# Order of the PE work inside one trip of the differential-attention phase: attention transposes, scores and head transposes, with the matching event plan

A Trainium2 kernel in raw Bass, reviewed for correctness before it was run.

## The reference

~~~python
import math
import jax, jax.numpy as jnp
from jax import lax
import numpy as np
D_MODEL = 1024
BATCH = 1
SEQ = 1024
DEPTH = 2
MIX_WIDTH = D_MODEL
A_WIDTH = MIX_WIDTH // 2
B_WIDTH = MIX_WIDTH - A_WIDTH
A_HEADS = 4
A_V_HEAD = A_WIDTH // A_HEADS
A_QK_HEAD = A_V_HEAD // 2
B_HEAD = 64
B_Q_HEADS = B_WIDTH // B_HEAD
B_KV_HEADS = 2
B_REP = B_Q_HEADS // B_KV_HEADS
GRID_W = 64
ROPE_THETA = 10000.0
NUM_BUCKETS = 32
MAX_DISTANCE = 128
Q_BLOCK = 128
EPS = 1e-6
SPLIT_SIZES = [A_WIDTH, A_WIDTH, A_WIDTH, A_WIDTH,
               B_WIDTH, B_KV_HEADS * B_HEAD, B_KV_HEADS * B_HEAD, B_WIDTH]
IN_COLS = sum(SPLIT_SIZES)
SPLIT_POINTS = [int(v) for v in np.cumsum(SPLIT_SIZES)[:-1]]
def rms_norm(x, g):
    xf = x.astype(jnp.float32)
    y = xf * lax.rsqrt(jnp.mean(xf * xf, axis=-1, keepdims=True) + EPS)
    return (y * g.astype(jnp.float32)).astype(x.dtype)
def t5_bucket(rel):
    nb = NUM_BUCKETS // 2
    max_exact = nb // 2
    n = jnp.abs(rel)
    large = max_exact + (jnp.log(jnp.maximum(n, 1).astype(jnp.float32) / max_exact)
                         / math.log(MAX_DISTANCE / max_exact) * (nb - max_exact)).astype(jnp.int32)
    large = jnp.minimum(large, nb - 1)
    return jnp.where(rel > 0, nb, 0) + jnp.where(n < max_exact, n, large)
def axial_rope_angles(n):
    rows = n // GRID_W
    row = jnp.repeat(jnp.arange(rows, dtype=jnp.float32), GRID_W)
    col = jnp.tile(jnp.arange(GRID_W, dtype=jnp.float32), rows)
    axis_dim = B_HEAD // 2
    inv = ROPE_THETA ** (-jnp.arange(0, axis_dim, 2, dtype=jnp.float32) / axis_dim)
    ang = jnp.concatenate([row[:, None] * inv, col[:, None] * inv], axis=-1)
    return jnp.cos(ang), jnp.sin(ang)
def apply_rope(x, cos, sin):
    xf = x.astype(jnp.float32).reshape(*x.shape[:-1], -1, 2)
    x0, x1 = xf[..., 0], xf[..., 1]
    c = cos[None, :, None, :]
    s = sin[None, :, None, :]
    out = jnp.stack([x0 * c - x1 * s, x0 * s + x1 * c], axis=-1).reshape(x.shape)
    return out.astype(x.dtype)
def diff_attention(q, k, v, lam, rel_bias):
    bn, s_len, h, _, d = q.shape
    dv = v.shape[-1]
    nblk = s_len // Q_BLOCK
    q = q * (d ** -0.5)
    qb = q.reshape(bn, nblk, Q_BLOCK, h, 2, d).transpose(1, 4, 0, 3, 2, 5)
    kt = k.transpose(3, 0, 2, 1, 4)
    vt = v.transpose(0, 2, 1, 3)
    kpos = jnp.arange(s_len, dtype=jnp.int32)
    starts = jnp.arange(nblk, dtype=jnp.int32) * Q_BLOCK
    def block(args):
        qblk, start = args
        qpos = start + jnp.arange(Q_BLOCK, dtype=jnp.int32)
        bias = rel_bias[t5_bucket(kpos[None, :] - qpos[:, None])]
        bias = bias.astype(jnp.float32).transpose(2, 0, 1)
        sc = jnp.einsum('cbhqd,cbhkd->cbhqk', qblk, kt).astype(jnp.float32) + bias
        p = jax.nn.softmax(sc, axis=-1)
        a = p[0] - lam * p[1]
        return jnp.einsum('bhqk,bhkv->bhqv', a.astype(vt.dtype), vt)
    o = lax.map(block, (qb, starts))
    return o.transpose(1, 0, 3, 2, 4).reshape(bn, s_len, h, dv)
def gqa_attention(q, k, v):
    bn, s_len, _, d = q.shape
    nblk = s_len // Q_BLOCK
    q = q * (d ** -0.5)
    qb = q.reshape(bn, nblk, Q_BLOCK, B_KV_HEADS, B_REP, d).transpose(1, 0, 3, 4, 2, 5)
    kt = k.transpose(0, 2, 1, 3)
    vt = v.transpose(0, 2, 1, 3)
    def block(qblk):
        sc = jnp.einsum('bgrqd,bgkd->bgrqk', qblk, kt).astype(jnp.float32)
        p = jax.nn.softmax(sc, axis=-1).astype(vt.dtype)
        return jnp.einsum('bgrqk,bgkd->bgrqd', p, vt)
    o = lax.map(block, qb)
    return o.transpose(1, 0, 4, 2, 3, 5).reshape(bn, s_len, B_Q_HEADS * d)
def first_inputs(seed: int = 0) -> dict:
    key = jax.random.key(seed)
    ks = jax.random.split(key, 10)
    f32 = jnp.float32
    x = jax.random.normal(ks[0], (BATCH, SEQ, D_MODEL), f32)
    rel_bias = 0.5 * jax.random.normal(ks[1], (NUM_BUCKETS, A_HEADS), f32)
    pre_norm_g = 1.0 + 0.05 * jax.random.normal(ks[2], (DEPTH, D_MODEL), f32)
    w_in = jax.random.normal(ks[3], (DEPTH, D_MODEL, IN_COLS), f32) * D_MODEL ** -0.5
    diff_lambda = 0.1 * jax.random.normal(ks[4], (DEPTH, 4, A_QK_HEAD), f32)
    diff_subln_g = 1.0 + 0.05 * jax.random.normal(ks[5], (DEPTH, A_V_HEAD), f32)
    q_norm_g = 1.0 + 0.05 * jax.random.normal(ks[6], (DEPTH, B_HEAD), f32)
    k_norm_g = 1.0 + 0.05 * jax.random.normal(ks[7], (DEPTH, B_HEAD), f32)
    w_out = jax.random.normal(ks[8], (DEPTH, MIX_WIDTH, D_MODEL), f32) * MIX_WIDTH ** -0.5
    post_norm_g = 1.0 + 0.05 * jax.random.normal(ks[9], (DEPTH, D_MODEL), f32)
    return {"x": x, "rel_bias": rel_bias, "pre_norm_g": pre_norm_g, "w_in": w_in,
            "diff_lambda": diff_lambda, "diff_subln_g": diff_subln_g,
            "q_norm_g": q_norm_g, "k_norm_g": k_norm_g, "w_out": w_out,
            "post_norm_g": post_norm_g}
def first_block(x, rel_bias, pre_norm_g, w_in, diff_lambda, diff_subln_g, q_norm_g, k_norm_g,
              w_out, post_norm_g):
    bn, s_len, _ = x.shape
    cos, sin = axial_rope_angles(s_len)
    for l in range(DEPTH):
        h = rms_norm(x, pre_norm_g[l])
        proj = h @ w_in[l]
        aq, ak, av, ag, bq, bk, bv, bg = jnp.split(proj, SPLIT_POINTS, axis=-1)
        lam_init = 0.8 - 0.6 * math.exp(-0.3 * l)
        lp = diff_lambda[l].astype(jnp.float32)
        lam = jnp.exp(jnp.sum(lp[0] * lp[1])) - jnp.exp(jnp.sum(lp[2] * lp[3])) + lam_init
        oa = diff_attention(aq.reshape(bn, s_len, A_HEADS, 2, A_QK_HEAD),
                            ak.reshape(bn, s_len, A_HEADS, 2, A_QK_HEAD),
                            av.reshape(bn, s_len, A_HEADS, A_V_HEAD), lam, rel_bias)
        oa = rms_norm(oa, diff_subln_g[l]) * (1.0 - lam_init)
        ya = oa.reshape(bn, s_len, A_WIDTH) * jax.nn.silu(ag)
        q = apply_rope(rms_norm(bq.reshape(bn, s_len, B_Q_HEADS, B_HEAD), q_norm_g[l]), cos, sin)
        k = apply_rope(rms_norm(bk.reshape(bn, s_len, B_KV_HEADS, B_HEAD), k_norm_g[l]), cos, sin)
        ob = gqa_attention(q, k, bv.reshape(bn, s_len, B_KV_HEADS, B_HEAD))
        yb = ob * jax.nn.silu(bg)
        y = jnp.concatenate([ya, yb], axis=-1) @ w_out[l]
        x = x + rms_norm(y, post_norm_g[l])
    return x
D_MIX = D_MODEL
A_WIDTH_2 = D_MIX // 2
A_GROUPS = 8
A_GDIM = A_WIDTH_2 // A_GROUPS
CHUNK = 128
B_HEADS = 8
HEAD_DIM = (D_MIX - A_WIDTH_2) // B_HEADS
B_WIDTH_2 = B_HEADS * HEAD_DIM
IDX_HEADS = 8
IDX_DIM = HEAD_DIM
TOPK_MAX = 256
LN_EPS = 1e-5
ALPHA = (2.0 * DEPTH) ** 0.25
BETA = (8.0 * DEPTH) ** -0.25
SPLITS = (A_WIDTH_2, A_WIDTH_2, A_WIDTH_2, B_WIDTH_2, HEAD_DIM, HEAD_DIM, B_WIDTH_2,
          IDX_HEADS * IDX_DIM, IDX_DIM, IDX_HEADS)
D_IN = sum(SPLITS)
SPLIT_POINTS_2 = tuple(int(p) for p in np.cumsum(SPLITS)[:-1])
def layer_norm(x, g=None, b=None):
    xf = x.astype(jnp.float32)
    mu = jnp.mean(xf, axis=-1, keepdims=True)
    var = jnp.mean(jnp.square(xf - mu), axis=-1, keepdims=True)
    y = (xf - mu) * lax.rsqrt(var + LN_EPS)
    if g is not None:
        y = y * g.astype(jnp.float32) + b.astype(jnp.float32)
    return y.astype(x.dtype)
def rope_tables(positions):
    inv_freq = ROPE_THETA ** (-jnp.arange(0, HEAD_DIM, 2, dtype=jnp.float32) / HEAD_DIM)
    ang = positions.astype(jnp.float32)[..., None] * inv_freq
    return jnp.cos(ang), jnp.sin(ang)
def apply_rope_2(x, cos, sin):
    x1, x2 = jnp.split(x.astype(jnp.float32), 2, axis=-1)
    return jnp.concatenate([x1 * cos - x2 * sin, x2 * cos + x1 * sin], axis=-1).astype(x.dtype)
def spatial_gating_unit(u, v, g_v, b_v, w_s, b_s):
    bn, s, _ = v.shape
    vn = layer_norm(v, g_v, b_v).reshape(bn, s // CHUNK, CHUNK, A_GROUPS, A_GDIM)
    causal = jnp.tril(jnp.ones((CHUNK, CHUNK), dtype=bool))
    w_m = jnp.where(causal[None], w_s, jnp.zeros_like(w_s))
    mixed = jnp.einsum('gts,bcsgd->bctgd', w_m, vn) + b_s.T[:, :, None]
    return u * mixed.reshape(bn, s, A_WIDTH_2)
def sparse_attention(q, k, v, q_idx, k_idx, w_idx):
    bn, s, _, _ = q.shape
    top = min(TOPK_MAX, s // 4)
    n_blk = s // Q_BLOCK
    key_pos = jnp.arange(s)
    attn_scale = HEAD_DIM ** -0.5
    w_scaled = w_idx * (IDX_HEADS ** -0.5)
    gather = jax.vmap(lambda tab, idx: tab[idx])
    def block(i):
        start = i * Q_BLOCK
        qb = lax.dynamic_slice_in_dim(q, start, Q_BLOCK, axis=1)
        qib = lax.dynamic_slice_in_dim(q_idx, start, Q_BLOCK, axis=1)
        wb = lax.dynamic_slice_in_dim(w_scaled, start, Q_BLOCK, axis=1)
        qpos = start + jnp.arange(Q_BLOCK)
        causal = key_pos[None, :] <= qpos[:, None]
        logits = jnp.einsum('bthd,bsd->bths', qib, k_idx) * (IDX_DIM ** -0.5)
        score = jnp.einsum('bth,bths->bts', wb, jax.nn.relu(logits)).astype(jnp.float32)
        score = jnp.where(causal[None], score, -jnp.inf)
        _, idx = lax.top_k(score, top)
        valid = idx <= qpos[None, :, None]
        k_sel = gather(k, idx)
        v_sel = gather(v, idx)
        sc = jnp.einsum('bthd,btkd->bthk', qb, k_sel).astype(jnp.float32) * attn_scale
        sc = jnp.where(valid[:, :, None, :], sc, -jnp.inf)
        p = jax.nn.softmax(sc, axis=-1).astype(v.dtype)
        return jnp.einsum('bthk,btkd->bthd', p, v_sel)
    out = lax.map(block, jnp.arange(n_blk))
    return out.transpose(1, 0, 2, 3, 4).reshape(bn, s, B_WIDTH_2)
def hybrid_layer(x, cond, cos, sin, w_ada, b_ada, w_in, v_norm_g, v_norm_b,
                 w_spatial, b_spatial, w_out, ln_g, ln_b):
    bn, s, _ = x.shape
    mod = cond @ w_ada + b_ada
    shift, scale, gate = jnp.split(mod, 3, axis=-1)
    h = layer_norm(x) * (1.0 + scale[:, None, :]) + shift[:, None, :]
    proj = h @ w_in
    u, v, z_a, q, k, val, z_b, q_idx, k_idx, w_idx = jnp.split(proj, SPLIT_POINTS_2, axis=-1)
    y_a = jax.nn.silu(z_a) * spatial_gating_unit(u, v, v_norm_g, v_norm_b, w_spatial, b_spatial)
    cq, sq = cos[:, :, None, :], sin[:, :, None, :]
    q = apply_rope_2(q.reshape(bn, s, B_HEADS, HEAD_DIM), cq, sq)
    k = apply_rope_2(k, cos, sin)
    q_idx = apply_rope_2(q_idx.reshape(bn, s, IDX_HEADS, IDX_DIM), cq, sq)
    k_idx = apply_rope_2(k_idx, cos, sin)
    y_b = jax.nn.silu(z_b) * sparse_attention(q, k, val, q_idx, k_idx, w_idx)
    y = jnp.concatenate([y_a, y_b], axis=-1) @ w_out
    return layer_norm(ALPHA * x + gate[:, None, :] * y, ln_g, ln_b)
def second_inputs(seed: int = 0) -> dict:
    key = jax.random.key(seed)
    ks = jax.random.split(key, 14)
    f32 = jnp.float32
    x = jax.random.normal(ks[0], (BATCH, SEQ, D_MODEL), f32)
    c = jax.random.normal(ks[1], (BATCH, D_MODEL), f32)
    offs = jax.random.randint(ks[2], (BATCH, 1), 0, 1024, dtype=jnp.int32)
    positions = (offs + jnp.arange(SEQ, dtype=jnp.int32)[None, :]).astype(jnp.int32)
    w_ada = 0.5 * D_MODEL ** -0.5 * jax.random.normal(ks[3], (DEPTH, D_MODEL, 3 * D_MODEL), f32)
    gate_one = jnp.concatenate([jnp.zeros((2 * D_MODEL,), f32), jnp.ones((D_MODEL,), f32)])
    b_ada = gate_one[None] + 0.02 * jax.random.normal(ks[4], (DEPTH, 3 * D_MODEL), f32)
    w_in = D_MODEL ** -0.5 * jax.random.normal(ks[5], (DEPTH, D_MODEL, D_IN), f32)
    v_norm_g = 1.0 + 0.02 * jax.random.normal(ks[6], (DEPTH, A_WIDTH_2), f32)
    v_norm_b = 0.02 * jax.random.normal(ks[7], (DEPTH, A_WIDTH_2), f32)
    w_spatial = CHUNK ** -0.5 * jax.random.normal(ks[8], (DEPTH, A_GROUPS, CHUNK, CHUNK), f32)
    b_spatial = 1.0 + 0.02 * jax.random.normal(ks[9], (DEPTH, A_GROUPS, CHUNK), f32)
    xavier = math.sqrt(2.0 / (D_MIX + D_MODEL))
    w_out = BETA * xavier * jax.random.normal(ks[10], (DEPTH, D_MIX, D_MODEL), f32)
    ln_g = 1.0 + 0.02 * jax.random.normal(ks[11], (DEPTH, D_MODEL), f32)
    ln_b = 0.02 * jax.random.normal(ks[12], (DEPTH, D_MODEL), f32)
    return {"x": x, "c": c, "positions": positions, "w_ada": w_ada, "b_ada": b_ada,
            "w_in": w_in, "v_norm_g": v_norm_g, "v_norm_b": v_norm_b,
            "w_spatial": w_spatial, "b_spatial": b_spatial, "w_out": w_out,
            "ln_g": ln_g, "ln_b": ln_b}
def second_block(x, c, positions, w_ada, b_ada, w_in, v_norm_g, v_norm_b,
              w_spatial, b_spatial, w_out, ln_g, ln_b):
    cos, sin = rope_tables(positions)
    cond = jax.nn.silu(c)
    for l in range(DEPTH):
        x = hybrid_layer(x, cond, cos, sin, w_ada[l], b_ada[l], w_in[l], v_norm_g[l], v_norm_b[l],
                         w_spatial[l], b_spatial[l], w_out[l], ln_g[l], ln_b[l])
    return x
def setup_inputs(seed=0):
    out = dict(first_inputs(seed))
    for name, value in second_inputs(seed + 1).items():
        if name != "x":
            out[name + "_2"] = value
    return out
def reference(
    x, rel_bias, pre_norm_g, w_in, diff_lambda, diff_subln_g, q_norm_g, k_norm_g, w_out,
    post_norm_g, c_2, positions_2, w_ada_2, b_ada_2, w_in_2, v_norm_g_2, v_norm_b_2,
    w_spatial_2, b_spatial_2, w_out_2, ln_g_2, ln_b_2,
):
    x = first_block(
        x, rel_bias, pre_norm_g, w_in, diff_lambda, diff_subln_g, q_norm_g, k_norm_g, w_out,
        post_norm_g,
    )
    return second_block(
        x, c_2, positions_2, w_ada_2, b_ada_2, w_in_2, v_norm_g_2, v_norm_b_2, w_spatial_2,
        b_spatial_2, w_out_2, ln_g_2, ln_b_2,
    )
_drawn_inputs = setup_inputs
def setup_inputs(seed=0):
    import zlib
    import numpy as np
    out = dict(_drawn_inputs(seed))
    spreads = {}
    factors = {'q_norm_g': 8.0,
     'k_norm_g': 8.0,
     'v_norm_g_2': 31.692,
     'v_norm_b_2': 29.407,
     'b_spatial_2': 8.0}
    for name, (base, spread) in spreads.items():
        noise = np.random.default_rng([zlib.crc32(name.encode()), seed]).standard_normal(out[name].shape)
        drawn = base * np.exp(spread * noise) if base else spread * noise
        out[name] = __import__('jax').numpy.asarray(drawn.astype(out[name].dtype))
    for name, factor in factors.items():
        out[name] = (out[name] * factor).astype(out[name].dtype)
    return out
~~~

## The kernel before

This version passed the check below.

Parts that the change does not touch are left out, as marked.

~~~python
import math
from contextlib import ExitStack
import numpy as np
import concourse.bass as bass
from concourse import mybir
ALU = mybir.AluOpType
ACT = mybir.ActivationFunctionType
F32 = mybir.dt.float32
F32R = mybir.dt.float32r
I32 = mybir.dt.int32
BF16 = mybir.dt.bfloat16
I16 = mybir.dt.int16
U16 = mybir.dt.uint16
AX = mybir.AxisListType.X
P = 128
BANK = 512
D = 1024
S = 1024
T = S // P
K = D // P
HALF = S // BANK
DEPTH = 2
HD = 64
A_HEADS = 4
B_HEADS = 8
NUM_BUCKETS = 32
NREL = 2 * S - 1
EPS = 1e-6
LN_EPS = 1e-5
THETA = 10000.0
TOPK = 256
ALPHA = (2.0 * DEPTH) ** 0.25
MASKED = -1e30
EARLY = 2
_named = {}
def unique(name):
    _named[name] = _named.get(name, 0) + 1
    return name if _named[name] == 1 else f"{name}_{_named[name]}"
class Phase:
# ... lines 40 to 47 left out
    def sem(self, name):
        s = self.nc.alloc_semaphore(unique(name))
# ... lines 50 to 60 left out
    def __exit__(self, *exc):
# ... lines 62 to 64 left out
        if exc[0] is None:
            for s in Phase.stale:
                self.nc.release_semaphore(s)
# ... lines 68 to 72 left out
def clear_stale(nc):
# ... lines 74 to 78 left out
    for s in Phase.stale:
        nc.release_semaphore(s)
# ... lines 81 to 88 left out
def rope_tables():
    rows = S // HD
    row = np.repeat(np.arange(rows, dtype=np.float32), 64)
    col = np.tile(np.arange(64, dtype=np.float32), rows)
# ... lines 93 to 115 left out
def build(nc, a, out):
    with ExitStack() as ctx:
        def sb(name, shape, dt=F32, c=ctx):
            return c.enter_context(nc.sbuf_tensor(unique(name), shape, dt))
        ps = ctx.enter_context(nc.psum_tensor("ps", [P, 8, BANK], F32))
# ... lines 121 to 123 left out
        env = dict(ps=ps, ident=ident, ones_mean=ones_mean, nhalf=nhalf, sb=sb,
                   xcur=nc.dram_tensor("xcur", [S, D], F32, kind="Internal").ap(),
                   bias_rows=nc.dram_tensor("bias_rows", [A_HEADS, 2 * S], F32, kind="Internal"),
                   bias_tiles=nc.dram_tensor("bias_tiles", [A_HEADS * P, 2 * S - P], F32, kind="Internal").ap(),
                   gates=nc.dram_tensor("gates", [2, 8, P, BANK], F32, kind="Internal").ap(),
                   ada_sums=nc.dram_tensor("ada_sums", [DEPTH, P, 3 * D], F32, kind="Internal").ap(),
                   gate_rows=nc.dram_tensor("gate_rows", [DEPTH, P, D], F32, kind="Internal").ap(),
# ... lines 131 to 134 left out
                   bias_ready=nc.alloc_semaphore("bias_ready"))
# ... lines 136 to 149 left out
def opening_phase(nc, a, env, x_from, gain_cols, hh, hl, early):
    TWO_PI = 2 * math.pi
# ... lines 152 to 154 left out
    LIMIT = 3.1415925
    ROUND = 1.5 * 2 ** 23
    H = HD // 2
    Q = T // 2
    with ExitStack() as c:
        def sb(name, shape, dt=F32):
            return c.enter_context(nc.sbuf_tensor(unique(name), shape, dt))
        onehot = sb("onehot", [NUM_BUCKETS, 2 * S])
        relb = sb("relb", [NUM_BUCKETS, A_HEADS])
        rows = sb("rows", [A_HEADS, 2 * S])
        cin = sb("c_in", [P, K])
        cth = sb("c_tanh", [P, K])
# ... lines 167 to 184 left out
        with Phase(nc) as ph:
# ... lines 186 to 228 left out
            def _(act):
# ... lines 230 to 261 left out
                for n in range(4):
                    act.wait_ge(mult, n + 1)
                    nc.scalar.activation(rows[:, n * BANK:(n + 1) * BANK], ps[0:A_HEADS, 4 + n, :],
                                         ACT.Copy).then_inc(copied, 1)
            @ph.block.tensor
            def _(pe):
# ... lines 268 to 278 left out
                for n in range(4):
                    nc.tensor.matmul(ps[0:A_HEADS, 4 + n, :], relb[:, :], onehot[:, n * BANK:(n + 1) * BANK],
                                     start=True, stop=True).then_inc(mult, 1)
            @ph.block.vector
# ... lines 283 to 334 left out
class Early:
    def __init__(self, nc, tile, weights):
        self.weights, self.tile = weights, tile
        self.slots = [(tile[:, i, :], nc.alloc_semaphore(unique("early_in"))) for i in range(EARLY)]
# ... lines 339 to 345 left out
def first_project_phase(nc, a, env, l, hh, hl, bq, bkv, aq, ak, av, cos_sin, qk_gain, early):
    ps = env["ps"]
    R = 4
    BQ, BKV, GATE_A, GATE_B, AV, AQ, AK = range(7)
    columns = [(2048, 512), (2560, 256), (1536, 512), (2816, 512), (1024, 512), (0, 512), (512, 512)]
    G = len(columns)
    C = G * K
    into = {BQ: bq, BKV: bkv, GATE_A: ak, GATE_B: aq, AV: av, AQ: aq, AK: ak}
    gates = (GATE_A, GATE_B)
    NH = B_HEADS + 2
    ADA = [(g, k) for g in range(3 * D // BANK) for k in range(K)]
    ADA_FROM = 4
# ... lines 358 to 361 left out
    SQUARES, POWER = opens(BKV), opens(BKV) + 4
    turns_at = {ch: t for t, ch in enumerate([28, 29, 30, 31, 32, 33, 34, 36])}
    with ExitStack() as c:
        def sb(name, shape, dt=F32):
            return c.enter_context(nc.sbuf_tensor(unique(name), shape, dt))
# ... lines 367 to 388 left out
        with Phase(nc) as ph:
# ... lines 390 to 399 left out
            def _(sp):
# ... lines 401 to 412 left out
                if l == 0:
                    src = env["bias_rows"].ap()
                    shifted = bass.AP(tensor=src.tensor, offset=P - 1, ap=[[2 * S, A_HEADS], [-1, P], [1, 2 * S - P]])
                    sp.dma_start(env["bias_tiles"].rearrange("(h p) m -> h p m", p=P),
                                 shifted).then_inc(env["bias_ready"], 16)
# ... lines 418 to 591 left out
def heads_phase(nc, env, tag, groups, queries, group_of, y_of, bias=None, load=(), ahead=(), gating=()):
    causal = bias is not None
    ps, ident = env["ps"], env["ident"]
    QB, RING, SLOTS, NS = 4, 16, 4, 4
    NP = len(group_of)
    NB, NSB, NG = 2 * T * NP, 4 * NP, len(groups)
    TURN, READ = 8, 13
# ... lines 599 to 625 left out
    START, END = -5, NB + 14
    plan = {g: [] for g in range(START, END + 1)}
    for z, (_, at) in enumerate(stacks):
        plan[at].append(("stack", z, 0))
        plan[at if at < 0 else at + 1].append(("stack", z, 1))
    for n in range(NSB):
        per = tiles(n) // QB
        for j in range(tiles(n)):
            plan[QB * n + TURN + j // per].append(("attn", n, j))
    order = [e for g in range(START, END + 1) for e in plan[g]]
    number = {e: i for i, e in enumerate(order)}
    rank = {e: i for i, e in enumerate([e for e in order if e[0] == "attn"])}
    moved = {e: i + 1 for i, e in enumerate([e for e in order if e[0] == "stack"])}
    last_tile = [number["attn", n, tiles(n) - 1] + 1 for n in range(NSB)]
    last_rank = [rank["attn", n, tiles(n) - 1] + 1 for n in range(NSB)]
    stack_of = {what: z for z, (what, _) in enumerate(stacks)}
    with ExitStack() as c:
        def sb(name, shape, dt=F32):
            return c.enter_context(nc.sbuf_tensor(unique(tag + name), shape, dt))
# ... lines 645 to 677 left out
        with Phase(nc, continued=True) as ph:
# ... lines 679 to 690 left out
            def _(act):
# ... lines 692 to 720 left out
                for i, (keys_of, _) in enumerate(groups):
                    nc.scalar.activation(stg[:, i, :, :].rearrange("p t (two d) -> p t two d", two=2),
                                         keys_of.unsqueeze(2).broadcast_to([P, T, 2, HD]), ACT.Copy).then_inc(staged, 1)
                for g in range(START, END + 1):
                    for e in plan.get(g - 1, []):
                        take(e)
                    n = (g - READ) // QB
# ... lines 728 to 734 left out
            def _(dve):
# ... lines 736 to 766 left out
                if not causal:
                    nc.vector.memset(zero[:, :], 0.0).then_inc(zeroed, 1)
                    dve.wait_ge(zeroed, 1)
                for g in range(START, END + 1):
                    if 0 <= g < NB:
                        shift(g)
                    if 1 <= g <= NB:
                        invert(g - 1)
                    for e in plan.get(g - 1, []):
                        take(e)
                    if 1 <= g <= NG:
# ... lines 778 to 781 left out
            def _(pool):
# ... lines 783 to 793 left out
                def gate(z):
# ... lines 795 to 797 left out
                    nc.gpsimd.tensor_tensor(y, y, total, ALU.mult).then_inc(mixed, 1)
                for g in range(START, END + 1):
                    if 1 <= g <= NB:
                        b = g - 1
# ... lines 802 to 810 left out
            def _(pe):
                def turn(e):
                    i = number[e]
                    if i >= 3:
# ... lines 815 to 818 left out
                            pe.wait_ge(tl_done, rank[before] + 1)
                    if e[0] == "stack":
                        _, z, side = e
                        what, at = stacks[z][0]
                        if what == "k" and side == 0:
                            pe.wait_ge(staged, at + 1)
                        for i in range(QB):
                            t = QB * side + i
                            src = stg[:, at, t, :] if what == "k" else queries(at)[:, t, :]
                            mm = nc.tensor.transpose(ps[:, bank(e), i * P:(i + 1) * P], src, ident[:, :])
                    else:
                        _, n, j = e
                        if j == 0:
                            pe.wait_ge(normed, rows_in(n)[-1] + 1)
                        for i in range(tile_lo(n, j) // P, QB):
                            mm = nc.tensor.transpose(ps[:, bank(e), i * P:(i + 1) * P],
                                                     prob(rows_in(n)[i])[:, j * P:(j + 1) * P], ident[:, :])
                    mm.then_inc(turned, 1)
                def product(e):
                    if e[0] == "stack":
                        return
                    _, n, j = e
                    kk, lo = rank[e], tile_lo(n, j)
                    pe.wait_ge(tl_done, kk + 1)
                    v = vv[:, group_at(n), j, :]
                    if j == 0 and (n == 0 or group_at(n) != group_at(n - 1)):
                        pe.wait_ge(v_lo, group_at(n) + 1)
                    if j == 0 and n >= 1:
                        pe.wait_ge(o_read, 2 * n)
                    nc.tensor.matmul(ps[:, 7, lo:], v, ath[:, kk % SLOTS, lo:], start=(j == 0), stop=False)
                    nc.tensor.matmul(ps[:, 7, lo:], v, atl[:, kk % SLOTS, lo:], start=False,
                                     stop=(j == tiles(n) - 1)).then_inc(pv_done, 1)
                def scores(g):
                    p, qb = divmod(g // 2, T)
                    if qb == 0:
                        pe.wait_ge(stk_lo, moved["stack", stack_of["q", p], 1])
                        pe.wait_ge(stk_lo, moved["stack", stack_of["k", group_of[p]], 1])
                    if g >= 2:
                        pe.wait_ge(shifted, g)
                    tok = slice(qb * P, (qb + 1) * P)
                    q_st, k_st = query_st[:, p % 2, :, :], key_st[:, group_of[p], :, :]
                    kn = keys(g)
                    w = BANK if not causal else kn // 2 if kn > BANK else max(kn, 2 * P)
                    for b in range(2 if kn > BANK else 1):
                        cols = slice(b * w, (b + 1) * w)
                        for i, (qe, ke) in enumerate([(0, 0), (0, 1), (1, 0)]):
                            for m in range(2):
                                rows = slice(m * HD, (m + 1) * HD)
                                mm = nc.tensor.matmul(ps[:, 2 * m + b, 0:w], q_st[rows, qe, tok], k_st[rows, ke, cols],
                                                      start=(i == 0), stop=(i == 2))
                    mm.then_inc(scored, 1)
                for g in range(START, END + 1):
                    for e in plan.get(g - 2, []):
                        product(e)
                    if g % 2 and 0 <= g + 1 < NB:
                        scores(g + 1)
                    for e in plan[g]:
                        turn(e)
        return Seam(ph, pv_done, len(rank), o_read, y_done, NP, mixed, len(gating))
def diff_phase(nc, env, aq, ak, av, gate_tiles, neg_lam, gain, first):
    ps, ident = env["ps"], env["ident"]
    QB, ROWS0, ROWS1, SLOTS, NS, NS0 = 4, 10, 3, 4, 4, 16
    NB, NSB = T * A_HEADS, 2 * A_HEADS
    START, END = -2, NB + 13
    plan = {g: [] for g in range(START, END + 1)}
    for h in range(A_HEADS):
        plan[T * h - 1 if h else START] += [("nat", h, w, e) for w in range(2) for e in range(HALF)]
    for n in range(NSB):
        for j in range(T):
            plan[QB * n + 6 + j // 2].append(("attn", n, j))
    order = [e for g in range(START, END + 1) for e in plan[g]]
    number = {e: i for i, e in enumerate(order)}
    rank = {e: i for i, e in enumerate([e for e in order if e[0] == "attn"])}
    part = {e: i for i, e in enumerate([e for e in order if e[0] == "nat"])}
    def turned_all(n):
        return number["attn", n, T - 1] + 1
    def multiplied_all(n):
        return rank["attn", n, T - 1] + 1
    def due(g, delay):
        n, i = divmod(g - delay, QB)
        return n if i == 0 and 0 <= n < NSB else None
    with ExitStack() as c:
        def sb(name, shape, dt=F32):
            return c.enter_context(nc.sbuf_tensor(unique("a_" + name), shape, dt))
        nat = sb("rows", [P, 2, 2, S], F32R)
        vv = sb("values", [P, 2, 2, T, P], F32R)
        bias_t = sb("bias", [P, 2, 2 * S - P])
        p0 = sb("prob0", [P, ROWS0, S])
        p1 = sb("prob1", [P, ROWS1, S])
        ath = sb("attn_t_hi", [P, SLOTS, BANK], F32R)
        atl = sb("attn_t_lo", [P, SLOTS, BANK], F32R)
        nm = sb("neg_max", [P, NS, 2])
        s0 = sb("sums0", [P, NS0])
        s1 = sb("sums1", [P, NS])
        ratio = sb("ratio", [P, NS])
        osb = sb("o_gained", [P, 2, BANK])
        osq = sb("o_sq", [P, BANK])
        dg = sb("o_diag", [P, BANK])
        sq4 = sb("o_sums_sq", [P, QB])
        var4 = sb("o_var", [P, QB])
        def gate_at(n):
            h, half = divmod(n, 2)
            return ak[:, QB * half:QB * (half + 1), h * P:(h + 1) * P]
        with Phase(nc) as ph:
            (nat_hi, nat_lo, v_hi, v_lo, turned, scored, shifted, exped, inverted, ratio_done, scaled, combined,
             th_done, tl_done, pv_done, o_read, mean_done, sq4_done, var_done, pow_done, diag_done, spread, o_scaled,
             y_done) = [ph.sem("a_" + n) for n in (
                 "nat_hi", "nat_lo", "v_hi", "v_lo", "turned", "scored", "shifted", "exped", "inverted", "ratio_done",
                 "scaled", "combined", "th_done", "tl_done", "pv_done", "o_read", "mean_done", "sq4_done", "var_done",
                 "pow_done", "diag_done", "spread", "o_scaled", "y_done")]
            bias_in, gate_in = ph.sems_of("a_bias_in", 2), ph.sems_of("a_gate_in", A_HEADS)
            def bank(e):
                return 4 + number[e] % 2
            def row0(g):
                return p0[:, g % ROWS0, :]
            def row1(g):
                return p1[:, g % ROWS1, :]
            def scale_of(w):
                return 1.0 if w else HD ** -0.5
            @ph.sync
            def _(sp):
                def bias(h):
                    if h >= 2:
                        sp.wait_ge(shifted, 2 * T * (h - 1))
                    sp.dma_start(bias_t[:, h % 2, :],
                                 env["bias_tiles"][h * P:(h + 1) * P, :]).then_inc(bias_in[h % 2], 16)
                def gate(n):
                    sp.wait_ge(turned, number["nat", n // 2, 1, HALF - 1] + 1)
                    sp.dma_start(gate_at(n), gate_tiles[n].rearrange("p (t c) -> p t c", c=P)).then_inc(gate_in[n // 2], 16)
                if first:
                    sp.wait_ge(env["bias_ready"], 16)
                for what, i in ((bias, 0), (bias, 1), (gate, 0), (gate, 1), (bias, 2), (gate, 2), (gate, 3), (bias, 3)):
                    what(i)
                for n in range(4, NSB):
                    gate(n)
            @ph.block.scalar
            def _(act):
                def take(e):
                    act.wait_ge(turned, number[e] + 1)
                    if e[0] == "nat":
                        _, h, w, half = e
                        if h >= 1:
                            act.wait_ge(scored, T * h)
                        nc.scalar.activation(nat[:, w, 0, half * BANK:(half + 1) * BANK], ps[:, bank(e), :], ACT.Copy,
                                             scale=scale_of(w)).then_inc(nat_hi, 1)
                        return
# ... lines 965 to 976 left out
                def exponents(g):
                    for m, row, out in ((0, row0(g), s0[:, g % NS0:g % NS0 + 1]),
# ... lines 979 to 984 left out
                        nc.scalar.activation(row, row, ACT.Exp, bias=nm[:, g % NS, m:m + 1], scale=-1.0,
                                             accum_out=out).then_inc(exped, 1)
                for g in range(START, END + 1):
                    for e in plan.get(g - 1, []):
                        take(e)
                    if due(g, 11) is not None:
# ... lines 991 to 993 left out
                    h, i = divmod(g, T)
                    if i == 3 and 0 <= h < A_HEADS:
                        if h >= 2:
                            act.wait_ge(pv_done, multiplied_all(2 * (h - 2) + 1))
                        nc.scalar.activation(vv[:, h % 2, 0, :, :], av[:, :, h * P:(h + 1) * P], ACT.Copy).then_inc(v_hi, 1)
            @ph.block.vector
            def _(dve):
                def take(e):
                    if e[0] == "nat":
                        _, h, w, half = e
                        cols = slice(half * BANK, (half + 1) * BANK)
                        dve.wait_ge(nat_hi, part[e] + 1)
                        nc.vector.scalar_tensor_tensor(nat[:, w, 1, cols], ps[:, bank(e), :], scale_of(w),
                                                       nat[:, w, 0, cols].bitcast(F32), ALU.mult,
                                                       ALU.subtract).then_inc(nat_lo, 1)
                        return
# ... lines 1010 to 1049 left out
                def scale_out(n):
                    dve.wait_ge(spread, n + 1)
                    nc.vector.tensor_tensor(osb[:, n % 2, :], osb[:, n % 2, :], ps[:, 7, :],
                                            ALU.mult).then_inc(o_scaled, 1)
                for g in range(START, END + 3):
                    if 2 <= g < NB + 2:
                        weigh(g - 2)
                    for e in plan.get(g - 1, []):
                        take(e)
                    if due(g, 13) is not None:
# ... lines 1060 to 1064 left out
                    h, i = divmod(g, T)
                    if i == 4 and 0 <= h < A_HEADS:
                        dve.wait_ge(v_hi, h + 1)
                        nc.vector.tensor_tensor(vv[:, h % 2, 1, :, :], av[:, :, h * P:(h + 1) * P],
                                                vv[:, h % 2, 0, :, :].bitcast(F32), ALU.subtract).then_inc(v_lo, 1)
            @ph.block.gpsimd
            def _(pool):
# ... lines 1072 to 1088 left out
                def gate(n):
# ... lines 1090 to 1093 left out
                    nc.gpsimd.tensor_tensor(y, osb[:, n % 2, :].rearrange("p (t c) -> p t c", c=P),
                                            gate_at(n), ALU.mult).then_inc(y_done, 1)
                for g in range(START, END + 3):
                    if 2 <= g < NB + 2:
                        combine(g - 2)
# ... lines 1099 to 1103 left out
            def _(pe):
                def turn(e):
                    i = number[e]
                    if i >= 2:
                        before = order[i - 2]
                        if before[0] == "nat":
                            pe.wait_ge(nat_lo, part[before] + 1)
                        else:
                            pe.wait_ge(tl_done, rank[before] + 1)
                    if e[0] == "nat":
                        _, h, w, half = e
                        for i in range(QB):
                            mm = nc.tensor.transpose(ps[:, bank(e), i * P:(i + 1) * P],
                                                     (ak if w else aq)[:, QB * half + i, h * P:(h + 1) * P], ident[:, :])
                    else:
                        _, n, j = e
                        if j == 0:
                            pe.wait_ge(combined, QB * (n + 1))
                        for i in range(QB):
                            mm = nc.tensor.transpose(ps[:, bank(e), i * P:(i + 1) * P],
                                                     p0[:, (QB * n + i) % ROWS0, j * P:(j + 1) * P], ident[:, :])
                    mm.then_inc(turned, 1)
                def product(e):
                    if e[0] == "nat":
                        return
                    _, n, j = e
                    kk, h = rank[e], n // 2
                    pe.wait_ge(tl_done, kk + 1)
                    if n % 2 == 0 and j == 0:
                        pe.wait_ge(v_lo, h + 1)
                    if j == 0 and n >= 1:
                        pe.wait_ge(o_read, 2 * n)
                    v_h, v_l = vv[:, h % 2, 0, j, :], vv[:, h % 2, 1, j, :]
                    p_h, p_l = ath[:, kk % SLOTS, :], atl[:, kk % SLOTS, :]
                    nc.tensor.matmul(ps[:, 6, :], v_h, p_h, start=(j == 0), stop=False)
                    nc.tensor.matmul(ps[:, 6, :], v_h, p_l, start=False, stop=False)
                    nc.tensor.matmul(ps[:, 6, :], v_l, p_h, start=False, stop=(j == T - 1)).then_inc(pv_done, 1)
                def scores(g):
                    h, qb = divmod(g, T)
                    if qb == 0:
                        pe.wait_ge(nat_lo, 4 * (h + 1))
                    if g >= 1:
                        pe.wait_ge(shifted, 2 * g)
                    q_cols = slice(qb * P, (qb + 1) * P)
                    for e in range(HALF):
                        k_cols = slice(e * BANK, (e + 1) * BANK)
                        for i, (q, k) in enumerate([(0, 0), (0, 1), (1, 0)]):
                            for m in range(2):
                                rows = slice(m * HD, (m + 1) * HD)
                                mm = nc.tensor.matmul(ps[:, 2 * m + e, :], nat[rows, 0, q, q_cols],
                                                      nat[rows, 1, k, k_cols], start=(i == 0), stop=(i == 2))
                    mm.then_inc(scored, 1)
                def mean(n):
                    pe.wait_ge(o_read, 2 * n + 2)
                    if n >= 1:
                        pe.wait_ge(o_scaled, n)
                    for i in range(QB):
                        mm = nc.tensor.matmul(ps[:, 7, i:i + 1], osq[:, i * P:(i + 1) * P], env["ones_mean"][:, 0:1],
                                              start=True, stop=True)
                    mm.then_inc(mean_done, 1)
                def widen(n):
                    pe.wait_ge(diag_done, n + 1)
                    nc.tensor.matmul(ps[:, 7, :], env["ones_mean"][:, :], dg[:, :], start=True,
                                     stop=True).then_inc(spread, 1)
                for g in range(START, END + 3):
                    for e in plan.get(g - 2, []):
                        product(e)
                    if 0 <= g < NB:
                        scores(g)
                    if due(g, 12) is not None:
                        mean(due(g, 12))
                    if due(g, 14) is not None:
                        widen(due(g, 14))
                    for e in plan.get(g, []):
                        turn(e)
def closing_phase(nc, a, env, source, w_out, x_from, x_to, hh, hl, late, free, post, following, opened, early, mod, seam):
    ps, ident = env["ps"], env["ident"]
    rms = post[0] == "rms"
    centred = following is not None and following[2]
    R, FIRST = 3, 3
    DVE_FULL = K // 2 if rms else 0
    raw, full, rows_of = free[0:R], free[R], free[R + 1:R + len(post)]
    O = len(opened)
    xt, yt, nt = late[0:4], late[4:6], late[6:8]
    with ExitStack() as c:
        def sb(name, shape, dt=F32):
            return c.enter_context(nc.sbuf_tensor(unique(name), shape, dt))
        wh = sb("o_w_hi", [P, K, D], F32R)
        wl = sb("o_w_lo", [P, K, D], F32R)
        ss = sb("o_ss", [P, 2, T])
        st = sb("o_st", [P, 2, 2, 2, 6])
        mv = sb("o_mv", [P, 2, T, 2])
        rstd = sb("o_rstd", [P, 2, T])
        nb = sb("o_shift", [P, 2, T])
        emits = {s: [] for s in range(T + 4)}
        if following is not None:
            for t in range(T):
                emits[t + 2].append(t)
        with Phase(nc, joins=seam.ph) as ph:
            w_in, x_in, stored = ph.sems_of("w_in", R), ph.sems_of("x_in", 4), ph.sems_of("stored", 4)
            (rows_in, src_hi, src_lo, w_hi, w_lo, prod_done, freed, x_new, normed, rows_done, turned, full_act,
             full_dve, out_hi, out_lo, own) = [ph.sem(n) for n in (
                 "rows_in", "src_hi", "src_lo", "w_hi", "w_lo", "prod_done", "freed", "x_new", "normed", "rows_done",
                 "turned", "full_act", "full_dve", "out_hi", "out_lo", "own")]
            squared, var_done, root, shifted = [ph.sems_of(n, 2) for n in ("squared", "var_done", "root", "shifted")]
            part_in, mod_bias, mod_sum, mod_taken, gate_out = [ph.sem(n) for n in (
                "part_in", "mod_bias", "mod_sum", "mod_taken", "gate_out")]
            def tokens(t):
                return slice(t * P, (t + 1) * P)
            def raw_of(k):
                return opened[k][0] if k < O else raw[(k - O) % R]
            def pair(t):
                return ps[:, 2 * (t % 3):2 * (t % 3) + 2, :].rearrange("p b n -> p (b n)")
            def by_tile(chunk):
                return chunk.rearrange("p (t c) -> p t c", c=P)
            def stat(row, e, t):
                return row[:, e, t:t + 1]
            @ph.sync
            def _(sp):
                sp.wait_ge(seam.pv_done, seam.products)
                for k in range(O, K):
                    if k >= O + R:
                        sp.wait_ge(w_lo, k - R + 1)
                    sp.dma_start(raw_of(k), w_out(k)).then_inc(w_in[(k - O) % R], 16)
                    if k == O + R - 1:
                        for line, src in zip(rows_of, post[1:]):
                            sp.dma_start(line, src).then_inc(rows_in, 16)
                        if mod is not None:
                            sp.dma_start(full, row(a["b_ada_2"][mod, 2 * D:])).then_inc(mod_bias, 16)
                if mod is not None:
                    sp.wait_ge(w_lo, K)
                    for i in range(R):
                        sp.dma_start(raw[i], env["ada_sums"][mod, :, i * D:(i + 1) * D]).then_inc(part_in, 16)
                sp.wait_ge(src_lo, K)
                for t in range(4):
                    sp.dma_start(xt[t], x_from[tokens(t), :]).then_inc(x_in[t], 16)
                if early is not None:
                    for ch, (tile, sem) in enumerate(early.slots):
                        sp.dma_start(tile, early.weights(ch)).then_inc(sem, 16)
                for t in range(T):
# ... lines 1244 to 1446 left out
            def _(pe):
                def multiply(t, ks):
                    for k in ks:
# ... lines 1450 to 1457 left out
                        if k == K - 1:
                            mm.then_inc(prod_done, 1)
                def turn(t):
                    if following is None:
                        return
# ... lines 1463 to 1486 left out
                for t in range(FIRST, T):
# ... lines 1488 to 1493 left out
                    if t == 4:
                        turn(1)
                    multiply(t, range(K // 2, K))
                    turn({3: 0, 4: 2, 5: 3, 6: 4, 7: 5}[t])
                turn(6)
                turn(7)
def rows_of_1024(*tensors):
    out = []
# ... lines 1502 to 1507 left out
def both_halves(nc, c):
    hh = c.enter_context(nc.sbuf_tensor(unique("hh"), [P, K, S], F32R, side="right"))
    hl = c.enter_context(nc.sbuf_tensor(unique("hl"), [P, K, S], F32R, side="right"))
    return hh, hl
def early_chunks(nc, a, c, name, l, c0):
    tile = c.enter_context(nc.sbuf_tensor(unique("w_early"), [P, EARLY, BANK], F32, side="right"))
    return Early(nc, tile, lambda ch: a[name][l, ch * P:(ch + 1) * P, c0:c0 + BANK])
def opening_rows(nc, c, w_out):
    tile = c.enter_context(nc.sbuf_tensor(unique("o_raw"), [P, 2, D], F32, side="right"))
    return [(tile[:, i, :], w_out(i), nc.alloc_semaphore(unique("opened"))) for i in range(2)]
def first_layer(nc, a, env, l, hs, hh, hl, early, x_from, x_to):
    following = ExitStack()
    with ExitStack() as outer:
        def sb(name, shape, dt=F32, c=outer):
            return c.enter_context(nc.sbuf_tensor(unique(name), shape, dt))
# ... lines 1523 to 1525 left out
        with ExitStack() as qs:
# ... lines 1527 to 1530 left out
            hs.close()
            diff_phase(nc, env, aq, ak, av, [env["gates"][0, n] for n in range(2 * A_HEADS)],
                       env["neg_lam"][:, l:l + 1], env["g_sub"][:, l:l + 1], l == 0)
        y_b = sb("y_b", [P, 4, S])
# ... lines 1535 to 1559 left out
def index_project_phase(nc, a, env, l, hh, hl, q_idx, kv, k_wide, v, v_mean, v_var, early):
    ps = env["ps"]
    R = 4
    Q_IDX, V, KEYS = range(3)
# ... lines 1564 to 1566 left out
    G = len(columns)
    C = G * K
# ... lines 1569 to 1572 left out
    with ExitStack() as c:
        def sb(name, shape, dt=F32):
            return c.enter_context(nc.sbuf_tensor(unique(name), shape, dt))
# ... lines 1576 to 1697 left out
def select_project_phase(nc, a, env, l, hh, hl, q, kv, v, v_mean, v_rstd, bs, y, masks, mask_at, early):
    ps, rope2 = env["ps"], env["rope2"]
    R = 3
    Q, GATE_B, GATE_A, U = range(4)
    columns = [1536, 2176, 1024, 0]
    G = len(columns)
    C = G * K
    FIRST, BITS, HALF_RANGE = TOPK // P, 16, 1 << 16
    BY_DVE, BY_ACT = [7, 3, 4, 2], [5, 6]
    ORDER = BY_DVE + BY_ACT
    def opens(g):
        return K * (g + 1) + R - 1
    ROPE_AT, TANH_B, TANH_A = opens(Q) + 1, opens(GATE_B) + 1, opens(GATE_A) + 1
# ... lines 1711 to 1716 left out
    with ExitStack() as c:
        def sb(name, shape, dt=F32):
            return c.enter_context(nc.sbuf_tensor(unique(name), shape, dt))
# ... lines 1720 to 1746 left out
        with Phase(nc) as ph:
# ... lines 1748 to 1774 left out
            def _(act):
# ... lines 1776 to 1807 left out
                for ch in range(C):
# ... lines 1809 to 1815 left out
                    for g in range(G - 1):
                        if ch == opens(g):
                            empty(g)
                    for u in tanh_at.get(ch, []):
                        bend(u)
                    while found < 2 * BITS and found < (ch if ch <= BITS else BITS + 1.25 * (ch - BITS - 2)):
# ... lines 1822 to 1837 left out
            def _(dve):
# ... lines 1839 to 1843 left out
                def after(n):
                    dve.wait_ge(own, n)
                spare_free, turn = [0, 0], [0]
                def count(qb, against, values, op):
                    z = turn[0] % 2
                    turn[0] += 1
                    if spare_free[z]:
                        after(spare_free[z])
# ... lines 1852 to 1934 left out
            def _(pool):
# ... lines 1936 to 1969 left out
                for ch in range(C):
# ... lines 1971 to 1981 left out
                    if 0 <= ch - ROPE_AT < T:
                        rotate_queries(ch - ROPE_AT)
                    for u in tanh_at.get(ch, []):
                        apply_gate(u)
                mask_weights()
# ... lines 1987 to 2018 left out
def index_phase(nc, env, q_idx, k_idx, q_st, masks, mask_at, early):
    ps, ident = env["ps"], env["ident"]
    FIRST = TOPK // P
    LOW = -3.0e38
    NP = B_HEADS // 2
    with ExitStack() as c:
        def sb(name, shape, dt=F32):
            return c.enter_context(nc.sbuf_tensor(unique(name), shape, dt))
        RL = 3
# ... lines 2028 to 2121 left out
def second_layer(nc, a, env, l, hs, hh, hl, early, x_to):
    following = ExitStack()
    with ExitStack() as outer:
        def sb(name, shape, dt=F32, c=outer):
            return c.enter_context(nc.sbuf_tensor(unique(name), shape, dt))
# ... lines 2127 to 2173 left out
_INS = ["x", "rel_bias", "pre_norm_g", "w_in", "diff_lambda", "diff_subln_g", "q_norm_g", "k_norm_g", "w_out",
        "post_norm_g", "c_2", "positions_2", "w_ada_2", "b_ada_2", "w_in_2", "v_norm_g_2", "v_norm_b_2",
        "w_spatial_2", "b_spatial_2", "w_out_2", "ln_g_2", "ln_b_2"]
_CONSTS = {"onehot": bucket_onehot, "cos_sin": rope_tables, "layer_constants": layer_constants,
           "inv_freq": inv_freq}
_LAYOUT = {"w_spatial_2": lambda v: v.transpose(0, 3, 1, 2),
# ... lines 2180 to 2184 left out
_MORE = {"b_ada_cols": "b_ada_2"}
_LAYOUT["b_ada_cols"] = lambda v: v[:, :2 * D].reshape(DEPTH, 2 * K, P).transpose(2, 0, 1)
def kernel(**inputs):
# ... lines 2188 to 2195 left out
    for name in _INS + list(_CONSTS) + list(_MORE):
        v = _CONSTS[name]() if name in _CONSTS else inputs[_MORE.get(name, name)]
        v = _np.ascontiguousarray(v)
        if name in _LAYOUT:
            v = _np.ascontiguousarray(_LAYOUT[name](v))
        arrays[f"in_{name}"] = v
        args[name] = nc.dram_tensor(f"in_{name}", v.shape, _mybir.dt.from_np(v.dtype), kind="ExternalInput").ap()
    out = nc.dram_tensor("out", (S, D), F32, kind="ExternalOutput").ap()
# ... lines 2204 to 2207 left out
~~~

## The change

The change reorders TensorE's work in each trip of `diff_phase`. The transposes of finished attention rows are issued right after the products and ahead of the next score matmuls, so that ACT and DVE can start splitting them earlier. The transposes that bring in the next head's Q and K stay at the end of the trip. The plan lists attention events before head events, so the numbering, the two-bank ring and the consumers' order follow the new issue order.

~~~diff
--- before.py
+++ after.py
@@ -880,13 +880,13 @@
     QB, ROWS0, ROWS1, SLOTS, NS, NS0 = 4, 10, 3, 4, 4, 16
     NB, NSB = T * A_HEADS, 2 * A_HEADS
     START, END = -2, NB + 13
     plan = {g: [] for g in range(START, END + 1)}
-    for h in range(A_HEADS):
-        plan[T * h - 1 if h else START] += [("nat", h, w, e) for w in range(2) for e in range(HALF)]
     for n in range(NSB):
         for j in range(T):
             plan[QB * n + 6 + j // 2].append(("attn", n, j))
+    for h in range(A_HEADS):
+        plan[T * h - 1 if h else START] += [("nat", h, w, e) for w in range(2) for e in range(HALF)]
     order = [e for g in range(START, END + 1) for e in plan[g]]
     number = {e: i for i, e in enumerate(order)}
     rank = {e: i for i, e in enumerate([e for e in order if e[0] == "attn"])}
     part = {e: i for i, e in enumerate([e for e in order if e[0] == "nat"])}
@@ -1167,16 +1167,20 @@
                                      stop=True).then_inc(spread, 1)
                 for g in range(START, END + 3):
                     for e in plan.get(g - 2, []):
                         product(e)
+                    for e in plan.get(g, []):
+                        if e[0] == "attn":
+                            turn(e)
                     if 0 <= g < NB:
                         scores(g)
                     if due(g, 12) is not None:
                         mean(due(g, 12))
                     if due(g, 14) is not None:
                         widen(due(g, 14))
                     for e in plan.get(g, []):
-                        turn(e)
+                        if e[0] == "nat":
+                            turn(e)
 def closing_phase(nc, a, env, source, w_out, x_from, x_to, hh, hl, late, free, post, following, opened, early, mod, seam):
     ps, ident = env["ps"], env["ident"]
     rms = post[0] == "rms"
     centred = following is not None and following[2]
~~~

## The check

The check is the build for the chip, then a run in the instruction-level simulator with its race detector on. The run must end, and the outputs must be finite and agree with the reference within bounds. The ways it can end:

A. it passes
B. a data race: two accesses to the same memory (SBUF, PSUM or DRAM) that nothing orders, a PSUM bank conflict among them
C. a semaphore race: a wait that different increments can meet, or an increment or clear that is not ordered with a wait and can change what the wait sees
D. deadlock or hang: instructions wait on each other for ever, whether the build finds the cycle, the simulator stops, or the run times out
E. NaN or inf turns up in an output or on the way
F. wrong values: finite, but they differ from the reference by more than the check allows
G. a read of memory that was never written or still holds another tile's data, or an access out of bounds
H. the build refuses the kernel: no space, an operand or instruction that the hardware rules do not allow, or a check of the builder such as low-precision accumulation
I. the chip stops the program with an error

## The review, before the run

The main risks are that the event numbers no longer match PE issue order, and that a PE wait moved ahead of `scores(g)` now depends on it.

**Numbering.** `order` flattens `plan[g]`, and `number` drives `bank(e)`, the `turned` thresholds and the `order[i - 2]` wait. Attention entries are now appended first and head entries second. PE runs two passes over `plan[g]`, `attn` then `nat`, with only non-turn work between them. Issue order therefore equals `number`. ACT and DVE walk the same list through `plan.get(g - 1, [])`. `rank` and `part` each keep their own order.

**Banks 4 and 5.** `bank(e) = 4 + number[e] % 2`, and each turn waits for DVE's take of `order[i - 2]`, the previous user of that bank. DVE reads last: its head take waits on `nat_hi`, and PE waits on `nat_lo` or `tl_done`. No write can overtake a reader.

**Deadlock, the doubtful place.** Attention events fall at 4n+6+j//2, so trips 6 to 37 have exactly two each. Head events fall at -2, 7, 15 and 23, four each. Two attention turns reach back only to the last two events of an earlier trip. Those are taken in ACT and DVE trip g, ahead of ACT's exponents and DVE's shift for g. Reaching that point needs `shifted` for g-1, hence `scores(g-1)`, which PE issued one trip earlier. Nothing waits on `scores(g)`.

Trip 7:
- Attention (0,2) and (0,3) wait on trip 6's events, taken in trip 7.
- `scores(7)` follows.
- The first two head turns now wait for `tl_done` of the trip-7 attention events, and the next two for `nat_lo`. All are taken in trip 8, after exponents and shift of row 7, which need `scores(7)`. That is already issued, because the head pass stayed behind `scores`. If all six turns had moved up, this would be a cycle.

Trip 8:
- Attention (0,4) and (0,5) wait for `nat_lo` 7 and 8.
- ACT's head take needs `scored` 8, met by `scores(0..7)`.
- `scores(8)` then needs `nat_lo` 8, already met.
- Trips 15/16 and 23/24 repeat the pattern.

**`combined`.** At j == 0, trip 4n+6, PE waits for 4(n+1) increments before `scores(4n+6)`. Pool issues `combine(4n+3)` first in trip 4n+5, and DVE issues `weigh(4n+3)` first in its trip 4n+5. The rows need scores only up to 4n+4 by program order. There is one trip of slack.

**`ath`/`atl` slots.** With SLOTS = 4 and two events per trip, a take of events planned at g reuses slots whose products PE issues first in trip g. Those products still precede the turns. Example: ranks 18 and 19 (trip 15) reuse the slots of 14 and 15 (planned at 13, multiplied in trip 15).

**`p0` ring.** `turned_all(n)` sits in trip 4n+9, so row 4n+10 can be written from trip 4n+10. The turns only move earlier. The waiting code is among the omitted lines, but its threshold comes from `number`.

**`nat` reuse.** ACT waits explicitly on `scored >= T * h`, so nothing depends on `turned` implying `scored`. DVE's low part follows `nat_hi`.

**Gate loads into `ak`.** SP waits `turned` for `number["nat", n // 2, 1, HALF - 1] + 1`, recomputed. It still means that head's K transposes are complete.

**Banks 6 and 7.** Product order is unchanged. `mean` and `widen` keep their relative place and their `o_read`, `o_scaled` and `diag_done` waits. Their inputs come from earlier trips (11 to 12, 13 to 14).

**Counts.** Each event is turned exactly once: 64 attention and 16 head, 80 increments of `turned`. `scored` remains one per row, 32. Trips beyond 45 give empty lists.

**Numerics and layout.** No operand, shape, dtype or start/stop flag changes.

The place that deserves the least trust is the `combined` wait ahead of `scores`, because the bodies of `weigh` and `combine` are not shown. Their call positions still leave the margin above.

A 91%, B 2%, C 1%, D 4%, E 0.5%, F 0.5%, G 0.5%, H 0.4%, I 0.1%

Forecast: A.

## The result

The version passed the check. It also gave the right result on a Trainium2 chip.

## An earlier try

An earlier version of this change deadlocked:

~~~text
DeadlockException: Deadlock detected!
simulate(): machine quiescent with 52 timeline(s) still parked — deadlock:
  core 0 I-3023: parked on SemWait { wait: SyncWait { sync_type: semaphore, id: 159, ant_name: Some("a_shifted"), wait_mode: sem_ge_imm, wait_value: Some(16), wait_reg: None }, receive_overhead_ns: 0 }
  core 0 I-3085: parked on SemWait { wait: SyncWait { sync_type: semaphore, id: 157, ant_name: Some("a_turned"), wait_mode: sem_ge_imm, wait_value: Some(7), wait_reg: None }, receive_overhead_ns: 4 }
  core 0 I-3559: parked on SemWait { wait: SyncWait { sync_type: semaphore, id: 158, ant_name: Some("a_scored"), wait_mode: sem_ge_imm, wait_value: Some(8), wait_reg: None }, receive_overhead_ns: 11 }
  core 0 I-4081: parked on SemWait { wait: SyncWait { sync_type: semaphore, id: 162, ant_name: Some("a_ratio_done"), wait_mode: sem_ge_imm, wait_value: Some(7), wait_reg: None }, receive_overhead_ns: 35 }
  core 0 I-4083: parked on DeviceAcquire { device: Engine { engine: Pool, component: WAIT_STAGE }, role: OTHER, parts: DeviceParts { mask: 65535, mode: 0 } }
[cut]
~~~

From that version to this one:

~~~diff
--- before.py
+++ after.py
@@ -875,23 +875,23 @@
                     for e in plan[g]:
                         turn(e)
         return Seam(ph, pv_done, len(rank), o_read, y_done, NP, mixed, len(gating))
 def diff_phase(nc, env, aq, ak, av, gate_tiles, neg_lam, gain, first):
     ps, ident = env["ps"], env["ident"]
     QB, ROWS0, ROWS1, SLOTS, NS, NS0 = 4, 10, 3, 4, 4, 16
     NB, NSB = T * A_HEADS, 2 * A_HEADS
     START, END = -2, NB + 13
     plan = {g: [] for g in range(START, END + 1)}
-    for h in range(A_HEADS):
-        plan[T * h - 1 if h else START] += [("nat", h, w, e) for w in range(2) for e in range(HALF)]
     for n in range(NSB):
         for j in range(T):
             plan[QB * n + 6 + j // 2].append(("attn", n, j))
+    for h in range(A_HEADS):
+        plan[T * h - 1 if h else START] += [("nat", h, w, e) for w in range(2) for e in range(HALF)]
     order = [e for g in range(START, END + 1) for e in plan[g]]
     number = {e: i for i, e in enumerate(order)}
     rank = {e: i for i, e in enumerate([e for e in order if e[0] == "attn"])}
     part = {e: i for i, e in enumerate([e for e in order if e[0] == "nat"])}
     def turned_all(n):
         return number["attn", n, T - 1] + 1
     def multiplied_all(n):
         return rank["attn", n, T - 1] + 1
     def due(g, delay):
~~~

## Which parts matter

Each of these was run through the same check:

- the change without its part at lines 884 to 885 (from `for h in range(A_HEADS):`) of the kernel before: deadlocked ("DeadlockException: Deadlock detected! / simulate(): machine quiescent with 73 timeline(s) still parked — deadlock: /   core 0 I-3019: parked on SemWait { wait: SyncWait { sync_type: semaphore, id: 157, ant_name: Some("a_turned"), wait_mode: sem_ge_imm, wait_value: Some(8), wait_reg: None }, receive_overhead_ns: 0 }")
- the change without its part at lines 1171 to 1171 (from `if 0 <= g < NB:`) of the kernel before: deadlocked ("DeadlockException: Deadlock detected! / simulate(): machine quiescent with 55 timeline(s) still parked — deadlock: /   core 0 I-3023: parked on SemWait { wait: SyncWait { sync_type: semaphore, id: 159, ant_name: Some("a_shifted"), wait_mode: sem_ge_imm, wait_value: Some(16), wait_reg: None }, receive_overhead_ns: 0 }")

## Why

The change holds because three things agree: the order in `plan[g]`, the order in which PE issues turns, and the position of the head turns after `scores(g)`.

**Numbers against issue order.** `number` comes from `order`, which flattens `plan[g]`. It sets the bank in `return 4 + number[e] % 2`, the `turned` thresholds, and the event two back in `before = order[i - 2]`. PE now turns attention events first and head events last. The moved loop lists them in the same order.

The numbers run:
- 0 to 3 for head 0, at trip -2;
- 4 and 5 for the attention events of trip 6;
- 6 and 7 for those of trip 7;
- 8 to 11 for head 1, also at trip 7.

Attention events (0,2) and (0,3) look back to 4 and 5, which PE turned one trip earlier.

**The earlier try decides this point.** It split the PE loop but left heads first in the plan. Head 1 was then 6 to 9, and attention (0,2) was 10. In trip 7 that turn looked back to `order[8]`, head event (1,1,0), whose `part` is 6, so PE had to wait for `nat_lo` 7. Of the head events, only the four of head 0 had been taken, so `nat_lo` stood at 4.

In code order the waiting turn stands before `scores(7)`, and the turn of (1,1,0) stands after it, on the same engine. PE therefore waited for work that it would issue only later.

The printed lines agree. A wait for `a_turned` 7 fits ACT's take of number 6, with only 0 to 5 turned. A wait for `a_scored` 8 fits a `scores(7)` that never ran. PE's own parked line is not among those printed, so its place follows from the count.

**Head turns after the scores.** In the passing version the first two head turns of trip 7 wait on `tl_done` of events 6 and 7. The next two wait on `nat_lo` of events 8 and 9. ACT's head-1 take also holds at `act.wait_ge(scored, T * h)`, which is 8 and needs `scores(7)`. Moving the head turns ahead of `scores` as well would close a cycle through that line (not run).

**The runs with a part left out.**
- Keeping lines 884 to 885 reads as listing every head event twice, because the second loop remains. The dictionaries then keep the last index. Head event (0,1,1) gets number 7, and `gate(0)` waits for 8, the `a_turned` 8 that is printed. The first head turn gets number 4 and looks back to (0,1,0), whose `part` is now 6. It waits for `nat_lo` 7 before anything has been turned.
- Leaving out the early loop removes every attention turn, since the last loop takes only `nat`. `turned` stops at 4 and the attention events are never taken. The printed wait for `a_shifted` 16 fits SP's `bias(2)`.

Neither run tests the order by itself. The earlier try does.

**Bank and slot reuse.** Banks 4 and 5 are guarded by `nat_lo` or `tl_done` of the event two back, whose reader on DVE comes last in the printed head take; the body of the attention take is left out. `ath` and `atl` reuse keeps its products at the head of the trip.

**Not settled.** The bodies of `weigh` and `combine` are left out, so the slack at `combined` rests on their call positions and on the pass. No timing is printed, so nothing shows whether the reorder gains anything.

## On a chip

The version also gave the right result on a Trainium2 chip, so the values are not left open by the simulator pass; speed is, since nothing shown gives a time. By the Trainium skill's page "PSUM — Partial Sum Buffer", the chip does not arbitrate two engines meeting in one bank and quadrant. In the code the `nat_lo` and `tl_done` waits in `turn` keep PE off the ring banks until DVE has read them.

## The review in hindsight

The forecast was right. The deciding step was the first one: "Issue order therefore equals `number`." The earlier try, which differs only in where the head loop of the plan stands, breaks exactly that statement and deadlocks.

The trip-by-trip count for trips 7 and 8 also stands, but for one detail. The review puts ACT's trip-8 takes after its exponents of row 7. In the earlier try the parked `a_turned` 7 fits ACT's take in trip 8 while `scored` was still short of 8, so those exponents seem to come after the takes. The conclusion does not depend on this. The look-backs, the `nat_lo` 7 and 8, and the need to keep the head pass behind `scores` all check out by number. The remark that moving all six turns up would close a cycle is supported by `act.wait_ge(scored, T * h)`, though it was not run.

One small weakness is that the review gave least trust to the `combined` wait, while every deadlock shown came from the event list and its matching turn loops. It checked that the numbering agreed but did not work out what the old plan order would have done with the split loop, which is the nearest slip.

## What to carry to other kernels

When a change reorders issue on one engine and the banks, thresholds or look-back waits come from a numbered event list, check that the list and the issue loop give the same order. With the old list order, the earlier try made PE wait in trip 7 for a turn that stood later in its own stream.
When a loop is split by event kind, check that each event is listed exactly once and issued exactly once. A list left in two places and a kind with no issuing loop both deadlocked here.
